# Final output scaling: three first-half pieces moved from the Vector engine to GpSimd, with a copied root and reordered stores

A Trainium2 kernel in raw Bass, reviewed for correctness before it was run.

## The reference

~~~python
import jax, jax.numpy as jnp
from jax import lax
import numpy as np
D_MODEL = 2048
BATCH = 1
SEQ = 256
DEPTH = 1
DEC_BATCH = 1
DEC_SEQ = 64
PAST_LEN = 128
CHUNK = 64
WINDOW = 128
WIN_CHUNKS = WINDOW // CHUNK
HEAD_DIM = 64
ATTN_WIDTH = D_MODEL // 2
N_Q_HEADS = ATTN_WIDTH // HEAD_DIM
N_KV_HEADS = N_Q_HEADS // 4
GQA_GROUP = N_Q_HEADS // N_KV_HEADS
KV_WIDTH = N_KV_HEADS * HEAD_DIM
POOL_WINDOWS = (2, 4, 8, 16)
N_POOL_GROUPS = len(POOL_WINDOWS)
POOL_WIDTH = D_MODEL - ATTN_WIDTH
POOL_GROUP_WIDTH = POOL_WIDTH // N_POOL_GROUPS
POOL_HIST = max(POOL_WINDOWS) - 1
D_FF = 4 * D_MODEL
PLE_DIM = 256
IN_WIDTH = ATTN_WIDTH + 2 * KV_WIDTH + POOL_WIDTH + 2 * D_MODEL
NORM_EPS = 1e-6
MASK_VALUE = -1e30
kernel_name = "chunk_causal_swa_sink_pool_hybrid_step"
def rmsnorm(x, g):
    xf = x.astype(jnp.float32)
    xf = xf * lax.rsqrt(jnp.mean(xf * xf, axis=-1, keepdims=True) + NORM_EPS)
    return (xf * g.astype(jnp.float32)).astype(x.dtype)
def alibi_slopes():
    h = np.arange(1, N_Q_HEADS + 1, dtype=np.float32)
    slopes = np.power(np.float32(2.0), -8.0 * h / N_Q_HEADS).astype(np.float32)
    return jnp.asarray(slopes).reshape(N_KV_HEADS, GQA_GROUP)
def block_attn(q, k, v, q_pos, k_pos, sinks):
    s = jnp.einsum('bnqkgd,bnskd->bnkgqs', q, k).astype(jnp.float32) * (HEAD_DIM ** -0.5)
    dist = jnp.abs(q_pos[:, :, None] - k_pos[:, None, :]).astype(jnp.float32)
    s = s - alibi_slopes()[None, None, :, :, None, None] * dist[None, :, None, None]
    qc = q_pos // CHUNK
    kc = k_pos // CHUNK
    valid = ((k_pos[:, None, :] >= 0)
             & (kc[:, None, :] <= qc[:, :, None])
             & (kc[:, None, :] > qc[:, :, None] - WIN_CHUNKS))
    s = jnp.where(valid[None, :, None, None], s, MASK_VALUE)
    sink = jnp.broadcast_to(sinks.astype(jnp.float32).reshape(N_KV_HEADS, GQA_GROUP)[None, None, :, :, None, None],
                            s.shape[:-1] + (1,))
    probs = jax.nn.softmax(jnp.concatenate([s, sink], axis=-1), axis=-1)[..., :-1]
    return jnp.einsum('bnkgqs,bnskd->bnqkgd', probs.astype(v.dtype), v)
def window_attention(q, k, v, hist_k, hist_v, sinks):
    bsz, L = q.shape[0], q.shape[1]
    if hist_k is None:
        nc = L // CHUNK
        qb = q.reshape(bsz, nc, CHUNK, N_KV_HEADS, GQA_GROUP, HEAD_DIM)
        kc = k.reshape(bsz, nc, CHUNK, N_KV_HEADS, HEAD_DIM)
        vc = v.reshape(bsz, nc, CHUNK, N_KV_HEADS, HEAD_DIM)
        pad = jnp.zeros_like(kc[:, :1])
        kb = jnp.concatenate([jnp.concatenate([pad, kc[:, :-1]], axis=1), kc], axis=2)
        vb = jnp.concatenate([jnp.concatenate([pad, vc[:, :-1]], axis=1), vc], axis=2)
        q_pos = jnp.arange(L, dtype=jnp.int32).reshape(nc, CHUNK)
        k_pos = jnp.concatenate([q_pos - CHUNK, q_pos], axis=1)
        new_k, new_v = k[:, -WINDOW:], v[:, -WINDOW:]
    else:
        qb = q.reshape(bsz, 1, L, N_KV_HEADS, GQA_GROUP, HEAD_DIM)
        k_all = jnp.concatenate([hist_k, k], axis=1)
        v_all = jnp.concatenate([hist_v, v], axis=1)
        kb, vb = k_all[:, None], v_all[:, None]
        q_pos = (PAST_LEN + jnp.arange(L, dtype=jnp.int32))[None]
        k_pos = jnp.concatenate([PAST_LEN - WINDOW + jnp.arange(WINDOW, dtype=jnp.int32),
                                 q_pos[0]])[None]
        new_k, new_v = k_all[:, -WINDOW:], v_all[:, -WINDOW:]
    out = block_attn(qb, kb, vb, q_pos, k_pos, sinks)
    return out.reshape(bsz, L, ATTN_WIDTH), new_k, new_v
def pool_mix(u, hist, pos0):
    L = u.shape[1]
    xp = jnp.concatenate([hist, u], axis=1).astype(jnp.float32)
    cs = jnp.concatenate([jnp.zeros_like(xp[:, :1]), jnp.cumsum(xp, axis=1)], axis=1)
    pos = pos0 + jnp.arange(L, dtype=jnp.int32)
    parts = []
    for g, w in enumerate(POOL_WINDOWS):
        sl = slice(g * POOL_GROUP_WIDTH, (g + 1) * POOL_GROUP_WIDTH)
        total = cs[:, POOL_HIST + 1:, sl] - cs[:, POOL_HIST + 1 - w:POOL_HIST + 1 - w + L, sl]
        cnt = jnp.minimum(w, pos + 1).astype(jnp.float32)
        parts.append(total / cnt[None, :, None])
    mean = jnp.concatenate(parts, axis=-1)
    return (mean - u.astype(jnp.float32)).astype(u.dtype)
def trunk_layer(h, p, hist_k, hist_v, hist_u, pos0, lw):
    bsz, L, _ = h.shape
    n1 = rmsnorm(h, lw['g_mix'])
    z = n1 @ lw['w_in']
    o = np.cumsum([0, ATTN_WIDTH, KV_WIDTH, KV_WIDTH, POOL_WIDTH, D_MODEL, D_MODEL])
    q = z[..., o[0]:o[1]].reshape(bsz, L, N_Q_HEADS, HEAD_DIM)
    k = z[..., o[1]:o[2]].reshape(bsz, L, N_KV_HEADS, HEAD_DIM)
    v = z[..., o[2]:o[3]].reshape(bsz, L, N_KV_HEADS, HEAD_DIM)
    u = z[..., o[3]:o[4]]
    g_a = z[..., o[4]:o[5]]
    g_b = z[..., o[5]:o[6]]
    a, new_k, new_v = window_attention(q, k, v, hist_k, hist_v, lw['sinks'])
    a = a @ lw['w_branch_a']
    if hist_u is None:
        hist_u = jnp.zeros((bsz, POOL_HIST, POOL_WIDTH), u.dtype)
        new_u = u[:, -POOL_HIST:]
    else:
        new_u = jnp.concatenate([hist_u, u], axis=1)[:, -POOL_HIST:]
    d = pool_mix(u, hist_u, pos0).reshape(bsz, L, N_POOL_GROUPS, POOL_GROUP_WIDTH)
    d = jnp.einsum('blgc,gce->blge', d, lw['pool_group_w']).reshape(bsz, L, POOL_WIDTH)
    b = (d * lw['pool_scale']) @ lw['w_branch_b']
    m = jax.nn.sigmoid(g_a) * a + jax.nn.sigmoid(g_b) * b
    h = h + m @ lw['w_out']
    hid = rmsnorm(h, lw['g_mlp']) @ lw['w_up']
    h = h + jnp.square(jax.nn.relu(hid)) @ lw['w_down']
    gate = jax.nn.sigmoid(rmsnorm(h, lw['g_ple']) @ lw['w_ple_gate'])
    e = rmsnorm((p @ lw['w_ple_proj']).astype(h.dtype), lw['g_ple_post'])
    h = h + gate * e
    return h, new_k, new_v, new_u
def setup_inputs(seed: int = 0) -> dict:
    key = jax.random.key(seed)
    ks = jax.random.split(key, 24)
    nrm = lambda k, shape, s=1.0: (jax.random.normal(k, shape, jnp.float32) * s)
    gain = lambda k, shape: 1.0 + 0.1 * jax.random.normal(k, shape, jnp.float32)
    return {
        'x_prompt': nrm(ks[0], (BATCH, SEQ, D_MODEL)),
        'x_sample': nrm(ks[1], (DEC_BATCH, DEC_SEQ, D_MODEL)),
        'cache_k': nrm(ks[2], (DEPTH, DEC_BATCH, WINDOW, N_KV_HEADS, HEAD_DIM)),
        'cache_v': nrm(ks[3], (DEPTH, DEC_BATCH, WINDOW, N_KV_HEADS, HEAD_DIM)),
        'state_pool': nrm(ks[4], (DEPTH, DEC_BATCH, POOL_HIST, POOL_WIDTH)),
        'p_prompt': nrm(ks[5], (DEPTH, BATCH, SEQ, PLE_DIM)),
        'p_sample': nrm(ks[6], (DEPTH, DEC_BATCH, DEC_SEQ, PLE_DIM)),
        'g_mix': gain(ks[7], (DEPTH, D_MODEL)),
        'w_in': nrm(ks[8], (DEPTH, D_MODEL, IN_WIDTH), D_MODEL ** -0.5),
        'attn_sinks': nrm(ks[9], (DEPTH, N_Q_HEADS), 0.5),
        'w_branch_a': nrm(ks[10], (DEPTH, ATTN_WIDTH, D_MODEL), ATTN_WIDTH ** -0.5),
        'pool_group_w': nrm(ks[11], (DEPTH, N_POOL_GROUPS, POOL_GROUP_WIDTH, POOL_GROUP_WIDTH), POOL_GROUP_WIDTH ** -0.5),
        'pool_scale': gain(ks[12], (DEPTH, POOL_WIDTH)),
        'w_branch_b': nrm(ks[13], (DEPTH, POOL_WIDTH, D_MODEL), POOL_WIDTH ** -0.5),
        'w_out': nrm(ks[14], (DEPTH, D_MODEL, D_MODEL), D_MODEL ** -0.5),
        'g_mlp': gain(ks[15], (DEPTH, D_MODEL)),
        'w_up': nrm(ks[16], (DEPTH, D_MODEL, D_FF), D_MODEL ** -0.5),
        'w_down': nrm(ks[17], (DEPTH, D_FF, D_MODEL), D_FF ** -0.5),
        'g_ple': gain(ks[18], (DEPTH, D_MODEL)),
        'w_ple_gate': nrm(ks[19], (DEPTH, D_MODEL, D_MODEL), D_MODEL ** -0.5),
        'w_ple_proj': nrm(ks[20], (DEPTH, PLE_DIM, D_MODEL), PLE_DIM ** -0.5),
        'g_ple_post': gain(ks[21], (DEPTH, D_MODEL)),
        'g_final': gain(ks[22], (D_MODEL,)),
    }
def reference(x_prompt, x_sample, cache_k, cache_v, state_pool, p_prompt, p_sample,
              g_mix, w_in, attn_sinks, w_branch_a, pool_group_w, pool_scale, w_branch_b,
              w_out, g_mlp, w_up, w_down, g_ple, w_ple_gate, w_ple_proj, g_ple_post, g_final):
    hp, hs = x_prompt, x_sample
    kp_l, vp_l, up_l, ksl, vsl, usl = [], [], [], [], [], []
    for i in range(DEPTH):
        lw = {'g_mix': g_mix[i], 'w_in': w_in[i], 'sinks': attn_sinks[i],
              'w_branch_a': w_branch_a[i], 'pool_group_w': pool_group_w[i],
              'pool_scale': pool_scale[i], 'w_branch_b': w_branch_b[i], 'w_out': w_out[i],
              'g_mlp': g_mlp[i], 'w_up': w_up[i], 'w_down': w_down[i], 'g_ple': g_ple[i],
              'w_ple_gate': w_ple_gate[i], 'w_ple_proj': w_ple_proj[i], 'g_ple_post': g_ple_post[i]}
        hp, kp, vp, up = trunk_layer(hp, p_prompt[i], None, None, None, 0, lw)
        hs, kk, vv, uu = trunk_layer(hs, p_sample[i], cache_k[i], cache_v[i], state_pool[i], PAST_LEN, lw)
        kp_l.append(kp); vp_l.append(vp); up_l.append(up)
        ksl.append(kk); vsl.append(vv); usl.append(uu)
    y_prompt = rmsnorm(hp, g_final)
    y_sample = rmsnorm(hs, g_final)
    new_k_prompt = jnp.stack(kp_l, 0)
    new_v_prompt = jnp.stack(vp_l, 0)
    new_pool_prompt = jnp.stack(up_l, 0)
    new_k_sample = jnp.stack(ksl, 0)
    new_v_sample = jnp.stack(vsl, 0)
    new_pool_sample = jnp.stack(usl, 0)
    return (y_prompt, y_sample, new_k_prompt, new_v_prompt, new_pool_prompt,
            new_k_sample, new_v_sample, new_pool_sample)
_drawn_inputs = setup_inputs
def setup_inputs(seed=0):
    import zlib
    import numpy as np
    out = dict(_drawn_inputs(seed))
    spreads = {}
    factors = {'attn_sinks': 8.0, 'g_ple': 4.642}
    for name, (base, spread) in spreads.items():
        noise = np.random.default_rng([zlib.crc32(name.encode()), seed]).standard_normal(out[name].shape)
        drawn = base * np.exp(spread * noise) if base else spread * noise
        out[name] = __import__('jax').numpy.asarray(drawn.astype(out[name].dtype))
    for name, factor in factors.items():
        out[name] = (out[name] * factor).astype(out[name].dtype)
    return out
~~~

## The kernel before

This version passed the check below.

Parts that the change does not touch are left out, as marked.

~~~python
from contextlib import ExitStack, contextmanager
import concourse.bass as bass
from concourse import mybir
ALU = mybir.AluOpType
ACT = mybir.ActivationFunctionType
AX = mybir.AxisListType
F32 = mybir.dt.float32
F32R = mybir.dt.float32r
P = 128
D = 2048
SEQ, DEC = 256, 64
T = DEC + SEQ
CHUNK = 64
HD = 64
NH, NKV = 16, 4
FF = 4 * D
PLE = 256
POOL_W = (16, 8, 4, 2)
HIST = max(POOL_W) - 1
EPS = 1e-6
MASK = -1e30
KD = D // P
KA = KD // 2
KP = PLE // P
NPAIR = NKV * HD // P
QPP = KA // NPAIR
FB = 4
KF = FF // P // FB
TILES = 16
UNIT = TILES * P
HALF = UNIT // 2
RAW = 4
SPLIT = 4
BANKS = 4
AHEAD = 2
SPLIT_AFTER = 4
U_FIRST = 0
U_KV = U_FIRST + 1
U_Q = U_KV + 2 * NPAIR
U_U = U_Q + KA
U_POOL = U_U + KA
U_MIX = U_POOL + 1
MIX = 6
U_OUT = U_MIX + KA * MIX
U_P0 = U_OUT + KD
U_MLP = U_P0 + 1
U_LAST = U_MLP + (FB - 1) * 2 * KF
U_GATE = U_LAST + 2 * KF
UNITS = U_GATE + KD
C_U = U_U - U_KV
C_POOL = C_U + KA
C_MIX = C_POOL + KA
C_OUT = C_MIX + KA * 8
C_P0 = C_OUT + KD
C_MLP = C_P0 + KD // 2
C_LAST = C_MLP + (FB - 1) * 2 * KF
C_GATE = C_LAST + 2 * KF
assert RAW == 4 and not any(c % BANKS for c in (C_U, C_POOL, C_MIX, C_OUT, C_P0, C_MLP, C_LAST, C_GATE))
STORED_FIRST = U_LAST - 1
def stored(u):
    return STORED_FIRST if u == U_FIRST else u - 1 if u < U_LAST else u
KX = 3 * CHUNK + SEQ
NB = T // CHUNK
KEYS = 2 * CHUNK
def window(b):
    return 0 if b == 0 else CHUNK * (b + 1)
PL = 2 * HIST + T
PL_S, PL_P = HIST, 2 * HIST + DEC
GROUPS = [(b, p) for p in range(NPAIR) for b in range(NB)]
NG = len(GROUPS)
STEPS = NG + 3
PAIR = QPP * CHUNK
assert PAIR == QPP // 2 * KEYS and NG % 2 == 0
U_STEP = U_Q + QPP
assert U_STEP + STEPS - 1 == U_POOL
DOUBLINGS = [POOL_W[c * P * len(POOL_W) // (KA * P)].bit_length() - 1 for c in range(KA)]
C_OWN = KA // 2
DOUBLED = [sum(DOUBLINGS[:c + 1]) for c in range(KA)]
@contextmanager
def fours(eng, first, end):
    with eng.Fori(0, (end - first) // 4, 1) as k:
        yield k * 4 + first
PARTS = ((0, T // 2), (T // 2, T))
LASTS = (KD - 2, KD - 1)
NLAST = len(LASTS)
TP = T // 2
NB_LAST = 2
X_PARTS = 8
HALVED = 3
WARM = 8
FIRST_PIECES = (0, HALF // 2, HALF)
SUM_AT = 12
Y_PIECES = ((0, 1), (1, 2), *((c, c + 2) for c in range(2, KD, 2)))
SUM_IN_LAST = 6
def small_ready(eng, used, full, u, n, o):
    if o % 4 == 3:
        eng.wait_ge(used, 2 * u + o // 4 + 1)
    else:
        eng.wait_ge(full, 6 * n + 3 * (o // 4) + o % 4 + 1)
def encoder_step(nc, x, cache_k, cache_v, hist, p_in, weights, gains, post_scale, sinks, alibi,
                 inv_count, ident_in, y, kv_prompt, kv_sample, pool_out):
    ctx = ExitStack()
    with ctx:
        def sb(name, cols, dt=F32, on=ctx):
            return on.enter_context(nc.sbuf_tensor(name, [P, cols], dt))
        def psum(name):
            return ctx.enter_context(nc.psum_tensor(name, [P, 512], F32))
        def sem(name):
            return ctx.enter_context(nc.semaphore(name))
        raw = sb("raw", RAW * UNIT)
        w_hi = sb("w_hi", SPLIT * HALF, F32R)
        w_lo = sb("w_lo", SPLIT * HALF, F32R)
        xa = sb("xa", 2 * KD * T, F32R)
        xa_hi, xa_lo = xa[:, 0:KD * T], xa[:, KD * T:2 * KD * T]
        xa_both = xa[:, :].rearrange("p (s c t) -> p s c t", s=2, c=KD)
        h = sb("h", KD * T)
        kx = h[:, KA * T:KA * T + NPAIR * KX]
        vx = h[:, KA * T + NPAIR * KX:KA * T + 2 * NPAIR * KX]
        with ExitStack() as first:
# ... lines 120 to 160 left out
        G_MIX, G_MLP, G_PLE, G_POST, G_FIN = range(5)
# ... lines 162 to 179 left out
        sm_ps = ctx.enter_context(nc.psum_tensor("sm_ps", [P, 2 * 512], F32))
# ... lines 181 to 184 left out
        spill = nc.dram_tensor("e_spill", (P, KA * T), F32, kind="Internal").ap()
# ... lines 186 to 232 left out
        at_t, at_tc = sem("at_t"), sem("at_tc")
        at_o = sem("at_o")
        at_h, at_l = sem("at_h"), sem("at_l")
        ms = sem("ms")
        mv = sem("mv")
        ml = sem("ml")
        fh, fl = sem("fh"), sem("fl")
        fs, fa = sem("fs"), sem("fa")
        hc = sem("hc")
        zero = sem("zero")
        eh, el = sem("eh"), sem("el")
        e_s, e_add = sem("e_s"), sem("e_add")
        uh, ul = sem("uh"), sem("ul")
        gs = sem("gs")
        gv = sem("gv")
        last_sq = sem("last_sq")
        spread = sem("spread")
        yv = sem("yv")
        half_set, last_root = sem("half_set"), sem("last_root")
        part_pre, part_gate = sem("part_pre"), sem("part_gate")
        part_mul, part_sum = sem("part_mul"), sem("part_sum")
        part_sq, part_add = sem("part_sq"), sem("part_add")
        part_out, part_low_in = sem("part_out"), sem("part_low_in")
        y_out_b = sem("y_out_b")
        CONSTS = 16 * (8 + 4 * NPAIR)
        block = ctx.enter_context(nc.Block())
        def y_part(t, part, c, end):
            a, z = PARTS[part]
            return t[:, :].rearrange("p (c t) -> p c t", c=KD)[:, c:end, a:z]
        @block.sync
        def _(sp):
            def load(u, stored_at, slot):
                nc.sync.dma_start(raw[:, slot * UNIT:(slot + 1) * UNIT],
                                  weights[bass.ds(stored_at * P, P), :]).then_inc(raw_in[slot], 16)
            def load_part(u, a, z, done):
                at = stored(u) * P
                nc.sync.dma_start(raw[:, u * UNIT + a:u * UNIT + z], weights[at:at + P, a:z]).then_inc(done, 16)
            def load_x(i):
                n = KD * T // X_PARTS
                nc.sync.dma_start(h[:, i * n:(i + 1) * n], x[:, i * n:(i + 1) * n]).then_inc(x_in[i], 16)
            for a, z, done in zip(FIRST_PIECES, (*FIRST_PIECES[1:], UNIT), (quarter_in, first_in[0], raw_in[0])):
                load_part(U_FIRST, a, z, done)
            load_x(0)
            load_x(1)
            load_part(1, 0, HALF, first_in[1])
            for i in range(2, 5):
                load_x(i)
            load_part(1, HALF, UNIT, raw_in[1])
            for i in range(5, X_PARTS):
# ... lines 282 to 296 left out
            for n in range(4):
                side, odd = divmod(n, 2)
                to, of = (slice(h * CHUNK, (h + 1) * CHUNK) for h in (odd, side))
                nc.sync.dma_start(sink_in[to, side * KA:(side + 1) * KA], sinks[of, :]).then_inc(const_in, 16)
            sp.wait_ge(used, 2)
            load(RAW, stored(RAW), 0)
            for u in range(RAW + 1, 2 * RAW):
                sp.wait_ge(lo_done, 2 * (u - RAW))
                load(u, stored(u), u % RAW)
            sp.wait_ge(ev_dve, KA // 2)
            sp.wait_ge(ev_act, KA // 2)
            nc.sync.dma_start(spill, e_first[:, :]).then_inc(spilled, 16)
            tail_at = U_LAST - (U_LAST - RAW) % RAW
            with fours(sp, 2 * RAW, tail_at) as u:
                for s in range(RAW):
                    sp.wait_ge(lo_done, 2 * u + (2 * s - 2 * RAW))
                    load(u + s, u + (s - 1), s)
            for u in range(tail_at, U_LAST):
                sp.wait_ge(lo_done, 2 * (u - RAW))
                load(u, stored(u), u % RAW)
            with fours(sp, U_LAST, UNITS) as u:
                for s in range(RAW):
                    sp.wait_ge(lo_done, 2 * u + (2 * s - 2 * RAW))
                    load(u + s, u + s, (U_LAST + s) % RAW)
            def store(part, i, done):
                c, end = Y_PIECES[i]
                sp.wait_ge(yv, part * len(Y_PIECES) + i + 1)
                nc.sync.dma_start(y_part(y, part, c, end), y_part(h, part, c, end)).then_inc(done, 16)
            for i in range(len(Y_PIECES)):
                store(0, i, y_out)
            for i in range(1, len(Y_PIECES), 2):
                store(1, i, y_out)
            sp.wait_ge(y_out, 16 * (len(Y_PIECES) + len(Y_PIECES) // 2))
        @block.gpsimd
        def _(pool):
            nc.gpsimd.memset(odd_sum, 0.0).then_inc(xodd, 1)
            for n in range(KD // 2):
                pool.wait_ge(xs, 2 * n + 2)
                pool.wait_ge(xodd, n + 1)
                nc.gpsimd.tensor_tensor(odd_sum, odd_sum, x_square(2 * n + 1), ALU.add).then_inc(xodd, 1)
            pool.wait_ge(xodd, KD // 2 + 1)
            def embedding_square(n, src, square):
                if n:
                    pool.wait_ge(e_add, n)
                nc.gpsimd.tensor_tensor(square[:, :], src, src, ALU.mult).then_inc(e_s, 1)
                pool.wait_ge(e_s, n + 1)
                nc.gpsimd.tensor_tensor(esum[:, :], esum[:, :], square[:, :], ALU.add).then_inc(e_add, 1)
            pool.wait_ge(ml, 2)
            pool.wait_ge(taken, U_Q - U_KV)
            for c in range(KA):
                if c % 2:
                    pool.wait_ge(ev_act, c // 2 + 1)
                else:
                    pool.wait_ge(ev_dve, c // 2 + 1)
                embedding_square(c, e_first[:, tt(c)], e_sq_first)
            pool.wait_ge(const_in, CONSTS)
            for n in range(4):
                if n:
                    pool.wait_ge(sink_done, n)
                side, odd = divmod(n, 2)
                rows = slice(odd * CHUNK, (odd + 1) * CHUNK)
# ... lines 358 to 361 left out
            def probabilities(g):
                pool.wait_ge(at_r, g + 1)
                pg = prob[:, (g % 3) * QPP * KEYS:(g % 3 + 1) * QPP * KEYS].rearrange("p (c k) -> p c k", c=QPP)
                of = rec[:, g * QPP:(g + 1) * QPP].unsqueeze(2).broadcast_to([P, QPP, KEYS])
                nc.gpsimd.tensor_tensor(pg, pg, of, ALU.mult).then_inc(at_p, 1)
            pool.wait_ge(sink_done, 4)
            for g in range(U_U - U_STEP - 1):
                probabilities(g)
            n = 0
            for c in range(KA):
# ... lines 372 to 374 left out
                    continue
                src = pline[:, (c % 2) * PL:(c % 2 + 1) * PL]
                pool.wait_ge(line_a, c + 1)
                pool.wait_ge(taken, C_U + c + 1)
                for k in range(DOUBLINGS[c]):
                    s = 1 << k
                    if k == 0 and c >= 2:
                        pool.wait_ge(p_d, 2 * c - 2)
                    if k == 1 and c:
                        pool.wait_ge(p_d, 2 * c)
                    dst = pacc[:, (n % 2) * PL:(n % 2 + 1) * PL]
                    if n:
                        pool.wait_ge(dbl, n)
                    nc.gpsimd.tensor_tensor(dst[:, 2 * s - 1:PL], src[:, 2 * s - 1:PL], src[:, s - 1:PL - s],
                                            ALU.add).then_inc(dbl, 1)
                    n += 1
                    src = dst
                    if k == min(2, DOUBLINGS[c]) - 1 and U_U - U_STEP - 1 + c < NG:
                        probabilities(U_U - U_STEP - 1 + c)
            for c in range(KA):
                pool.wait_ge(taken, C_P0 + c + 1)
                embedding_square(KA + c, e[:, tt(c)], e_sq)
            nc.gpsimd.memset(minus_half[:, :], -0.5).then_inc(half_set, 1)
            pool.wait_ge(half_set, 1)
            for part in range(2):
                cols = slice(part * NB_LAST, (part + 1) * NB_LAST)
                pool.wait_ge(n_var, 5 + part)
                nc.gpsimd.tensor_tensor(last_r[:, cols], last_var[:, cols], minus_half[:, cols],
                                        ALU.pow).then_inc(last_root, 1)
        @block.tensor
        def _(pe):
            def unit(u, parity, chunk, bank, depth, x_hi, x_lo, moving=None, ready=None, inner=False, spare={}):
                for t in range(TILES):
                    o, k = divmod(t, depth)
                    half = t // 8
                    if t % 8 == 0:
                        pe.wait_ge(lo_done, 2 * u + (half - 1))
                    if k == 0 and o not in spare and not (isinstance(chunk, int) and chunk + o < BANKS):
                        pe.wait_ge(taken, chunk + (o - BANKS + 1))
                    if ready:
                        ready(o, k)
                    at = (2 * parity + half) * HALF + (t % 8) * P
                    out = spare.get(o, acc[(bank + o) % BANKS])[:, 0:T]
                    m = moving(o, k) if moving else k
                    nc.tensor.matmul(out, w_hi[:, at:at + P], x_hi[:, m * T:(m + 1) * T], start=k == 0, stop=False)
                    nc.tensor.matmul(out, w_hi[:, at:at + P], x_lo[:, m * T:(m + 1) * T], start=False, stop=False)
                    mm = nc.tensor.matmul(out, w_lo[:, at:at + P], x_hi[:, m * T:(m + 1) * T],
                                          start=False, stop=k == depth - 1)
                    if t % 8 == 7:
                        mm.then_inc(used, 1)
                    elif inner and k == depth - 1:
                        mm.then_inc(full, 1)
            def partition_sum(n, *sources):
                if n >= 2:
# ... lines 429 to 500 left out
            for u in range(U_KV, U_STEP):
                unit(u, u % 2, u - U_KV, (u - U_KV) % BANKS, KD, xa_hi, xa_lo,
                     ready=(lambda o, k: pe.wait_ge(xl, k + 1)) if u == U_KV else None)
                if u == U_KV + 2:
                    pe.wait_ge(ev_act, KA // 2)
# ... lines 506 to 533 left out
            with fours(pe, U_OUT, U_P0) as u:
                for s in range(4):
                    unit(u + s, (U_OUT + s) % 2, u + (s + C_OUT - U_OUT), s, KD, xb_hi, xb_lo,
                         ready=(lambda o, k: pe.wait_ge(ml, 2 + k + 1)) if s == 0 else None)
            def embed(u, chunk):
                unit(u, u % 2, chunk, 0, KP, p_hi, p_lo, moving=lambda o, k: k,
# ... lines 540 to 542 left out
            def up_down(u0, c0, n, at, between=None):
                with fours(pe, 0, KF) as i:
                    for s in range(4):
                        unit(i + u0 + s, (at + s) % 2, i + c0 + s, s, KD, xa_hi, xa_lo,
                             ready=(lambda o, k: pe.wait_ge(fl, k + 1)) if s == 0 else None)
                if between:
                    between()
                with fours(pe, 0, KF) as i:
                    for s in range(4):
                        unit(i + u0 + (KF + s), (at + s) % 2, i + c0 + (KF + s), s, KF, xb_hi, xb_lo,
                             ready=(lambda o, k: pe.wait_ge(ul, n + (2 + k + 1))) if s == 0 else None)
            with pe.Fori(0, FB - 1, 1) as b:
                up_down(b * (2 * KF) + U_MLP, b * (2 * KF) + C_MLP, b * KF, U_MLP)
# ... lines 556 to 560 left out
            for s in range(4):
                gate(U_GATE, s, (lambda o, k: pe.wait_ge(fl, KD + k + 1)) if s == 0 else None)
                if s == 0:
                    split_sum(3)
# ... lines 565 to 593 left out
            def fillers(n):
                for i in range(n):
                    nc.tensor.matmul(acc[LASTS[0] % BANKS][:, :], w_hi[:, 0:P], xa_hi[:, 0:4 * P], start=True, stop=True)
            def token_sums(bank, src, at, first, last):
                for i, new in enumerate((0, TP - P)):
                    mm = nc.tensor.matmul(bank[:, i:i + 1], src[:, at + new:at + new + P], ones[:, 0:1],
                                          start=first and (i == 0 or last), stop=last and (i == 1 or first))
                return mm
            def spread_root(bank, part):
                pe.wait_ge(last_root, part + 1)
                for i, (new, end) in enumerate(((0, P), (P, TP))):
# ... lines 605 to 608 left out
            def first_sum():
                pe.wait_ge(part_add, NLAST)
                token_sums(m_ps, sumsq, 0, True, True).then_inc(n_mm, 1)
            for c in LASTS:
# ... lines 613 to 628 left out
        def _(act):
# ... lines 630 to 681 left out
            for c in range(KD):
                if c >= 4:
                    act.wait_ge(*((xodd, c // 2) if c % 2 else (xadd, c // 2 - 1)))
                nc.scalar.activation(x_square(c), h[:, tt(c)], ACT.Square).then_inc(xs, 1)
                if c == SPLIT_AFTER:
# ... lines 687 to 703 left out
            for n, bank in enumerate((s_ps, t_ps, o_ps)):
                act.wait_ge(v_tr, n + 1)
                m = min(4, NB * NPAIR - 4 * n) * P
                nc.scalar.activation(vt[:, 4 * n * P:4 * n * P + m], bank[:, 0:m], ACT.Copy).then_inc(v_copy, 1)
            def moves(i):
                if i % 2 == 0 and 0 <= i - 4 < NG:
# ... lines 710 to 801 left out
            def square(n, parity):
                act.wait_ge(fa, n + 1)
                nc.scalar.activation(duo(sq, parity), duo(tv, parity), ACT.Square).then_inc(fs, 1)
            def out_chunks(first, end):
                with fours(act, first, end) as i:
                    for s in range(4):
# ... lines 808 to 817 left out
            root(1, sumsq, r)
            def up(u0, c0, n, at, first=0, end=KF):
                with fours(act, first, end) as i:
                    for s in range(4):
# ... lines 822 to 835 left out
            act.wait_ge(ul, 2 + FB * KF)
            def last_down(first, end):
                with fours(act, first, end) as i:
                    for s in range(4):
# ... lines 840 to 864 left out
                gate(c, c % 2)
            def part_gated(n, c, part):
                act.wait_ge(part_pre, n + 1)
                nc.scalar.activation(half(tv, c % 2, part), half(tv, c % 2, part), ACT.Sigmoid).then_inc(part_gate, 1)
                act.wait_ge(part_sum, n + 1)
                if n == 2 * NLAST - 1:
                    nc.scalar.activation(half(sq, c % 2, part), half(tv, c % 2, part), ACT.Square).then_inc(last_sq, 1)
                elif c != LASTS[-1]:
                    nc.scalar.activation(half(sq, c % 2, part), half(tv, c % 2, part), ACT.Square).then_inc(part_sq, 1)
                nc.scalar.activation(half(h, c, part), half(tv, c % 2, part), ACT.Copy,
                                     scale=gain(G_FIN, c)).then_inc(part_out, 1)
            def mean_square(part, bank):
                act.wait_ge(n_mm, 5 + part)
                nc.scalar.activation(last_var[:, part * NB_LAST:(part + 1) * NB_LAST], bank[:, 0:NB_LAST], ACT.Copy,
                                     bias=EPS, scale=1.0 / D).then_inc(n_var, 1)
            act.wait_ge(fa, 2 + 2 * KD + LASTS[0])
            n = 0
            for part, bank in enumerate((m_ps, t_ps)):
                for c in LASTS:
                    part_gated(n, c, part)
                    n += 1
                mean_square(part, bank)
            for i in range(0, len(Y_PIECES), 2):
                c, end = Y_PIECES[i]
                act.wait_ge(yv, len(Y_PIECES) + i + 1)
                nc.scalar.dma_start(y_part(y, 1, c, end), y_part(h, 1, c, end)).then_inc(y_out_b, 16)
            act.wait_ge(y_out_b, 16 * (len(Y_PIECES) // 2 + 1))
        @block.vector
        def _(dve):
            def split(u, at, halves=range(2)):
                for half in halves:
                    dve.wait_ge(hi_done, 2 * u + (half - 1))
                    dst = (2 * (at % 2) + half) * HALF
                    src = (at % RAW) * UNIT + half * HALF
                    nc.vector.tensor_tensor(w_lo[:, dst:dst + HALF], raw[:, src:src + HALF],
                                            w_hi[:, dst:dst + HALF], ALU.subtract).then_inc(lo_done, 1)
            def ahead(u, at, halves=range(2)):
                split(u + AHEAD, at + AHEAD, halves)
            def factor(n, var, out, cols=T):
                inverse_root(n, var, out, cols)
                newton(n, var, out, cols)
            def inverse_root(n, var, out, cols=T):
                dve.wait_ge(n_mm, n + 1)
                nc.vector.tensor_scalar(var[:, 0:cols], sums[n % 2][:, 0:cols], 1.0 / D, EPS,
                                        ALU.mult, ALU.add).then_inc(n_var, 1)
                dve.wait_ge(n_std, n + 1)
                nc.vector.reciprocal(out[:, 0:cols], out[:, 0:cols]).then_inc(n_r, 1)
            def newton(n, var, out, cols=T):
                v, f = var[:, 0:cols], out[:, 0:cols]
                dve.wait_ge(n_r, 4 * n + 1)
                nc.vector.tensor_tensor(v, v, f, ALU.mult).then_inc(n_r, 1)
                dve.wait_ge(n_r, 4 * n + 2)
                nc.vector.scalar_tensor_tensor(out=v, in0=v, scalar=-0.5, in1=f,
                                               op0=ALU.mult, op1=ALU.mult).then_inc(n_r, 1)
                dve.wait_ge(n_r, 4 * n + 3)
                nc.vector.scalar_tensor_tensor(out=f, in0=v, scalar=1.5, in1=f,
                                               op0=ALU.add, op1=ALU.mult).then_inc(n_r, 1)
                dve.wait_ge(n_r, 4 * n + 4)
            def part_low(n, of):
# ... lines 924 to 942 left out
            def low(c):
                dve.wait_ge(xh, c + 1)
                nc.vector.scalar_tensor_tensor(out=xa_lo[:, tt(c)], in0=h[:, tt(c)], scalar=gain(G_MIX, c),
                                               in1=xa_hi[:, tt(c)], op0=ALU.mult, op1=ALU.subtract).then_inc(xl, 1)
            evict_first(0)
            evict_first(2)
# ... lines 949 to 974 left out
            for n, line in enumerate((kx, vx)):
                for p in range(NPAIR):
# ... lines 977 to 980 left out
                    nc.vector.tensor_tensor(line[:, at + 3 * CHUNK:at + KX], acc[u][:, DEC:T], r[:, DEC:T],
                                            ALU.mult).then_inc(taken, 1)
                    if u == 0:
                        ahead(U_KV + 2, U_KV + 2, [1])
# ... lines 985 to 998 left out
            def queries(u):
                dve.wait_ge(used, 2 * u + 2)
                two, odd = divmod(u - U_Q, 2)
                nc.vector.tensor_tensor(
                    q[:, two * 2 * T:(two + 1) * 2 * T].rearrange("p (b o t) -> p b o t", b=NB, o=2)[:, :, odd, :],
                    acc[(u - U_KV) % BANKS][:, 0:T].rearrange("p (b t) -> p b t", b=NB),
                    r[:, :].rearrange("p (b t) -> p b t", b=NB), ALU.mult).then_inc(taken, 1)
                ahead(u, u, [0])
                denominators(u - U_STEP - 1)
# ... lines 1008 to 1010 left out
            def step(i):
# ... lines 1012 to 1020 left out
                if i < NG:
# ... lines 1022 to 1028 left out
                    nc.vector.scalar_tensor_tensor(
# ... lines 1030 to 1032 left out
                        in1=bias[:, p * QPP * KEYS:(p + 1) * QPP * KEYS].rearrange("p (s k) -> p s k", s=2),
                        op0=ALU.mult, op1=ALU.add).then_inc(at_s, 1)
                    dve.wait_ge(at_s, i + 1)
                    if b == 1:
# ... lines 1037 to 1042 left out
            def pool_mean(c):
# ... lines 1044 to 1056 left out
                nc.vector.tensor_tensor(pfix[:, :], sums[:, PL_P:PL_P + HIST], icnt[:, g * HIST:(g + 1) * HIST],
                                        ALU.mult).then_inc(p_d, 1)
                dve.wait_ge(p_d, 2 * c + 1)
                nc.vector.tensor_tensor(out[:, DEC:DEC + HIST], pfix[:, :], line[:, PL_P:PL_P + HIST],
# ... lines 1061 to 1082 left out
            for u in range(U_U, U_POOL):
# ... lines 1084 to 1089 left out
                nc.vector.tensor_tensor(line[:, PL_S:PL_S + DEC], ps[:, 0:DEC], r[:, 0:DEC], ALU.mult)
                nc.vector.tensor_tensor(line[:, PL_P:PL], ps[:, DEC:T], r[:, DEC:T], ALU.mult).then_inc(taken, 1)
                if 0 < c <= C_OWN:
                    pool_mean(c - 1)
# ... lines 1094 to 1106 left out
            for c in range(KA):
# ... lines 1108 to 1115 left out
                nc.vector.scalar_tensor_tensor(out=b_lo[:, tt(c)], in0=of[:, 0:T],
                                               scalar=pscale[:, c:c + 1], in1=b_hi[:, tt(c)], op0=ALU.mult, op1=ALU.subtract).then_inc(taken, 1)
            ahead(U_POOL, U_POOL)
            step(STEPS - 1)
            with dve.Fori(0, KA // 2, 1) as jj:
                for g in range(2):
# ... lines 1122 to 1125 left out
                    for s in range(4):
                        dve.wait_ge(used, 2 * u + (2 * s + 2))
                        nc.vector.tensor_tensor(sg[:, tt(s)], acc[s][:, 0:T], r[:, :], ALU.mult).then_inc(taken, 1)
                        ahead(u + s, at + s)
                    for s in range(2):
                        dve.wait_ge(used, 2 * u + (2 * 4 + s + 1))
                        dve.wait_ge(ms, j * 4 + (s + 1))
                        nc.vector.tensor_tensor(sg[:, tt(s)], acc[s][:, 0:T], sg[:, tt(s)], ALU.mult).then_inc(taken, 1)
                    ahead(u + 4, at + 4)
                    for s in range(2):
                        dve.wait_ge(used, 2 * u + (2 * 5 + s + 1))
                        dve.wait_ge(ms, j * 4 + (2 + s + 1))
                        nc.vector.tensor_tensor(sg[:, tt(2 + s)], acc[2 + s][:, 0:T], sg[:, tt(2 + s)],
                                                ALU.mult).then_inc(taken, 1)
                        dve.wait_ge(taken, c0 + (6 + s + 1))
                        m = bass.ds((j * 2 + s) * T, T)
# ... lines 1142 to 1145 left out
                    ahead(u + 5, at + 5)
            def residual(c, bank, out):
                nc.vector.tensor_tensor(out, h[:, tt(c)], acc[bank][:, 0:T], ALU.add).then_inc(taken, 1)
            def finish(n, c, g, high, low, parity):
                dve.wait_ge(fh, n + 1)
                nc.vector.scalar_tensor_tensor(out=low[:, tt(c)], in0=duo(tv, parity), scalar=gain(g, c),
                                               in1=high[:, tt(c)], op0=ALU.mult, op1=ALU.subtract).then_inc(fl, 1)
                add_square(n, parity)
            def add_square(n, parity):
# ... lines 1155 to 1158 left out
            dve.wait_ge(h_in, 16)
            def out_chunks(first, end):
                with fours(dve, first, end) as i:
                    for s in range(4):
# ... lines 1163 to 1184 left out
            clear_sum(1)
            def up(u0, c0, n, at, first=0, end=KF):
                with fours(dve, first, end) as i:
                    for s in range(4):
                        dve.wait_ge(used, 2 * i + 2 * u0 + (2 * s + 2))
                        nc.vector.scalar_tensor_tensor(out=duo(tv, s % 2), in0=acc[s][:, 0:T], scalar=0.0,
                                                       in1=r[:, :], op0=ALU.max, op1=ALU.mult).then_inc(taken, 1)
                        ahead(i + u0 + s, at + s)
                        dve.wait_ge(uh, i + n + (s + 1))
# ... lines 1194 to 1205 left out
            up(U_LAST, C_LAST, (FB - 1) * KF, U_LAST, SUM_AT, KF)
            def last_down(first, end):
                with fours(dve, first, end) as i:
                    for s in range(4):
# ... lines 1210 to 1222 left out
            clear_sum(2)
            def ple_chunk(n, bank, between=None):
                parity = bank % 2
                dve.wait_ge(hc, n + (2 * KD + 1))
                dve.wait_ge(used, 2 * n + (2 * U_GATE + 2))
                nc.vector.tensor_tensor(duo(tv, parity), acc[bank][:, 0:T], r[:, :], ALU.mult).then_inc(taken, 1)
                if between:
                    between()
                nc.vector.scalar_tensor_tensor(out=ple[:, :], in0=e[:, tt(n)], scalar=gain(G_POST, n), in1=re[:, :],
                                               op0=ALU.mult, op1=ALU.mult).then_inc(gv, 1)
                dve.wait_ge(gv, 3 * n + 1)
                dve.wait_ge(gs, n + 1)
                nc.vector.tensor_tensor(ple[:, :], ple[:, :], duo(tv, parity), ALU.mult).then_inc(gv, 1)
                dve.wait_ge(gv, 3 * n + 2)
                nc.vector.tensor_tensor(duo(tv, parity), h[:, tt(n)], ple[:, :], ALU.add).then_inc(gv, 1)
# ... lines 1238 to 1246 left out
            for i, c in enumerate(LASTS):
                nc.vector.scalar_tensor_tensor(out=sg[:, tt(i)], in0=e[:, tt(c)], scalar=gain(G_POST, c), in1=re[:, :],
                                               op0=ALU.mult, op1=ALU.mult).then_inc(gv, 1)
            def order(c, part):
                return part * NLAST + LASTS.index(c)
            def part_evict(c, part, between=None):
# ... lines 1253 to 1263 left out
                if part == 1:
# ... lines 1265 to 1267 left out
                    dve.wait_ge(part_low_in, LASTS.index(c) + 1)
                nc.vector.tensor_tensor(to, to, r[:, a:z], ALU.mult).then_inc(part_pre, 1)
            def part_product(c, part):
                n = order(c, part)
                dve.wait_ge(gv, 3 * LASTS[0] + LASTS.index(c) + 1)
                dve.wait_ge(part_gate, n + 1)
                own = half(sg, LASTS.index(c), part)
                nc.vector.tensor_tensor(own, own, half(tv, c % 2, part), ALU.mult).then_inc(part_mul, 1)
            def part_chunk(c, part):
                n = order(c, part)
                dve.wait_ge(part_mul, n + 1)
                nc.vector.tensor_tensor(half(tv, c % 2, part), half(h, c, part), half(sg, LASTS.index(c), part),
                                        ALU.add).then_inc(part_sum, 1)
            def part_square(part):
                n = order(LASTS[-1], part)
                of = half(tv, LASTS[-1] % 2, part)
                dve.wait_ge(part_sum, n + 1)
                nc.vector.tensor_tensor(half(sq, LASTS[-1] % 2, part), of, of, ALU.mult).then_inc(last_sq, 1)
            def part_total(c, part):
                if c == LASTS[-1]:
                    dve.wait_ge(last_sq, part + 1)
                    dve.wait_ge(part_add, part * NLAST + NLAST - 1)
                else:
                    dve.wait_ge(part_sq, part * (NLAST - 1) + LASTS.index(c) + 1)
                    dve.wait_ge(fa, 2 + 2 * KD + LASTS[0])
                own = half(sumsq, 0, part)
                nc.vector.tensor_tensor(own, own, half(sq, c % 2, part), ALU.add).then_inc(part_add, 1)
            def scaled(part, bank, i):
                c, end = Y_PIECES[i]
                if end > LASTS[0]:
                    dve.wait_ge(part_out, (part + 1) * NLAST)
                if i == 0:
                    dve.wait_ge(hc, 2 * KD + LASTS[0] + 2)
                    dve.wait_ge(spread, part + 1)
                by = bank[:, 0:TP].unsqueeze(1).broadcast_to([P, end - c, TP])
                nc.vector.tensor_tensor(y_part(h, part, c, end), y_part(h, part, c, end), by, ALU.mult).then_inc(yv, 1)
            first, last = LASTS
            part_evict(first, 0)
            part_product(first, 0)
            part_chunk(first, 0)
            part_total(first, 0)
            part_evict(last, 0)
            part_product(last, 0)
            part_chunk(last, 0)
            part_square(0)
            part_total(last, 0)
            part_evict(first, 1)
            part_product(first, 1)
            part_chunk(first, 1)
            part_evict(last, 1, lambda i: scaled(0, s_ps, i))
            part_total(first, 1)
            part_product(last, 1)
            scaled(0, s_ps, 2)
            part_chunk(last, 1)
            for i in range(3, len(Y_PIECES)):
                scaled(0, s_ps, i)
            for i in range(len(Y_PIECES)):
                scaled(1, o_ps, i)
def _tiles(w, np):
    i, o = w.shape
    return w.reshape(i // P, P, o // P, P).transpose(2, 1, 0, 3)
def _units(w, np):
    t = _tiles(w, np)
    per = TILES // t.shape[2]
    n = t.shape[0] // per
    return t.reshape(n, per, P, t.shape[2], P).transpose(0, 2, 1, 3, 4).reshape(n, P, UNIT)
def kernel(**inputs):
    import numpy as np
    import concourse.bacc as bacc
    from concourse.bass_utils import run_bass_kernel_spmd
    a = {k: np.asarray(v) for k, v in inputs.items()}
    heads = [8 * p + 4 * s + c for p in range(NPAIR) for c in range(QPP) for s in range(2)]
    qcols = np.concatenate([np.arange(hd * HD, (hd + 1) * HD) for hd in heads])
    width = KA * P // len(POOL_W)
    pcols = np.arange(KA * P).reshape(len(POOL_W), width)[::-1].ravel()
    w_in = a["w_in"][0]
    o = np.cumsum([0, NH * HD, NKV * HD, NKV * HD, KA * P, D, D])
    part = [w_in[:, o[n]:o[n + 1]] for n in range(6)]
    ga, gb = _units(part[4], np), _units(part[5], np)
# ... lines 1347 to 1393 left out
    for name, v in arrays.items():
        v = np.ascontiguousarray(v)
        sent[f"in_{name}"] = v
        args[name] = nc.dram_tensor(f"in_{name}", v.shape, mybir.dt.from_np(v.dtype), kind="ExternalInput").ap()
    for name, shape in outs.items():
        args[name] = nc.dram_tensor(f"out_{name}", shape, F32, kind="ExternalOutput").ap()
# ... lines 1400 to 1411 left out
~~~

## The change

The last step multiplies each piece of `h` by the spread inverse root and stores it to `y`. The change takes three of the nine first-half pieces off the Vector engine and gives them to GpSimd, which is mostly idle by then. GpSimd cannot read PSUM, so the Vector engine first copies the spread root from `s_ps` into the first half of `r`, which both engines then use. The store order and the `yv` thresholds follow the new split, so second-half scaling can start sooner.

~~~diff
--- before.py
+++ after.py
@@ -91,8 +91,10 @@
 FIRST_PIECES = (0, HALF // 2, HALF)
 SUM_AT = 12
 Y_PIECES = ((0, 1), (1, 2), *((c, c + 2) for c in range(2, KD, 2)))
 SUM_IN_LAST = 6
+POOL_PIECES = (6, 7, 8)
+STORE_ORDER = (0, 1, 2, 6, 3, 4, 7, 5, 8)
 def small_ready(eng, used, full, u, n, o):
     if o % 4 == 3:
         eng.wait_ge(used, 2 * u + o // 4 + 1)
     else:
@@ -253,8 +255,9 @@
         part_mul, part_sum = sem("part_mul"), sem("part_sum")
         part_sq, part_add = sem("part_sq"), sem("part_add")
         part_out, part_low_in = sem("part_out"), sem("part_low_in")
         y_out_b = sem("y_out_b")
+        r_copied, y_pool = sem("r_copied"), sem("y_pool")
         CONSTS = 16 * (8 + 4 * NPAIR)
         block = ctx.enter_context(nc.Block())
         def y_part(t, part, c, end):
             a, z = PARTS[part]
@@ -319,11 +322,16 @@
                     sp.wait_ge(lo_done, 2 * u + (2 * s - 2 * RAW))
                     load(u + s, u + s, (U_LAST + s) % RAW)
             def store(part, i, done):
                 c, end = Y_PIECES[i]
-                sp.wait_ge(yv, part * len(Y_PIECES) + i + 1)
+                if part:
+                    sp.wait_ge(yv, POOL_PIECES[0] + i + 1)
+                elif i in POOL_PIECES:
+                    sp.wait_ge(y_pool, i - POOL_PIECES[0] + 1)
+                else:
+                    sp.wait_ge(yv, i + 1)
                 nc.sync.dma_start(y_part(y, part, c, end), y_part(h, part, c, end)).then_inc(done, 16)
-            for i in range(len(Y_PIECES)):
+            for i in STORE_ORDER:
                 store(0, i, y_out)
             for i in range(1, len(Y_PIECES), 2):
                 store(1, i, y_out)
             sp.wait_ge(y_out, 16 * (len(Y_PIECES) + len(Y_PIECES) // 2))
@@ -395,13 +403,21 @@
                 pool.wait_ge(taken, C_P0 + c + 1)
                 embedding_square(KA + c, e[:, tt(c)], e_sq)
             nc.gpsimd.memset(minus_half[:, :], -0.5).then_inc(half_set, 1)
             pool.wait_ge(half_set, 1)
-            for part in range(2):
+            def root_of(part):
                 cols = slice(part * NB_LAST, (part + 1) * NB_LAST)
                 pool.wait_ge(n_var, 5 + part)
                 nc.gpsimd.tensor_tensor(last_r[:, cols], last_var[:, cols], minus_half[:, cols],
                                         ALU.pow).then_inc(last_root, 1)
+            root_of(0)
+            pool.wait_ge(r_copied, 1)
+            pool.wait_ge(part_out, NLAST)
+            for i in POOL_PIECES:
+                c, end = Y_PIECES[i]
+                by = r[:, 0:TP].unsqueeze(1).broadcast_to([P, end - c, TP])
+                nc.gpsimd.tensor_tensor(y_part(h, 0, c, end), y_part(h, 0, c, end), by, ALU.mult).then_inc(y_pool, 1)
+            root_of(1)
         @block.tensor
         def _(pe):
             def unit(u, parity, chunk, bank, depth, x_hi, x_lo, moving=None, ready=None, inner=False, spare={}):
                 for t in range(TILES):
@@ -885,9 +901,9 @@
                     n += 1
                 mean_square(part, bank)
             for i in range(0, len(Y_PIECES), 2):
                 c, end = Y_PIECES[i]
-                act.wait_ge(yv, len(Y_PIECES) + i + 1)
+                act.wait_ge(yv, POOL_PIECES[0] + i + 1)
                 nc.scalar.dma_start(y_part(y, 1, c, end), y_part(h, 1, c, end)).then_inc(y_out_b, 16)
             act.wait_ge(y_out_b, 16 * (len(Y_PIECES) // 2 + 1))
         @block.vector
         def _(dve):
@@ -1298,9 +1314,12 @@
                     dve.wait_ge(part_out, (part + 1) * NLAST)
                 if i == 0:
                     dve.wait_ge(hc, 2 * KD + LASTS[0] + 2)
                     dve.wait_ge(spread, part + 1)
-                by = bank[:, 0:TP].unsqueeze(1).broadcast_to([P, end - c, TP])
+                    if part == 0:
+                        nc.vector.tensor_copy(r[:, 0:TP], bank[:, 0:TP]).then_inc(r_copied, 1)
+                        dve.wait_ge(r_copied, 1)
+                by = (bank if part else r)[:, 0:TP].unsqueeze(1).broadcast_to([P, end - c, TP])
                 nc.vector.tensor_tensor(y_part(h, part, c, end), y_part(h, part, c, end), by, ALU.mult).then_inc(yv, 1)
             first, last = LASTS
             part_evict(first, 0)
             part_product(first, 0)
@@ -1318,9 +1337,9 @@
             part_total(first, 1)
             part_product(last, 1)
             scaled(0, s_ps, 2)
             part_chunk(last, 1)
-            for i in range(3, len(Y_PIECES)):
+            for i in range(3, POOL_PIECES[0]):
                 scaled(0, s_ps, i)
             for i in range(len(Y_PIECES)):
                 scaled(1, o_ps, i)
 def _tiles(w, np):
~~~

## The check

The check is the build for the chip, then a run in the instruction-level simulator with its race detector on. The run must end, and the outputs must be finite and agree with the reference within bounds. The ways it can end:

A. it passes
B. a data race: two accesses to the same memory (SBUF, PSUM or DRAM) that nothing orders, a PSUM bank conflict among them
C. a semaphore race: a wait that different increments can meet, or an increment or clear that is not ordered with a wait and can change what the wait sees
D. deadlock or hang: instructions wait on each other for ever, whether the build finds the cycle, the simulator stops, or the run times out
E. NaN or inf turns up in an output or on the way
F. wrong values: finite, but they differ from the reference by more than the check allows
G. a read of memory that was never written or still holds another tile's data, or an access out of bounds
H. the build refuses the kernel: no space, an operand or instruction that the hardware rules do not allow, or a check of the builder such as low-precision accumulation
I. the chip stops the program with an error

## The review, before the run

**`r[:, 0:TP]`, a live buffer written again (least trusted place).** The new `tensor_copy(r[:, 0:TP], bank[:, 0:TP])` overwrites the inverse root of the PLE norm. The visible readers left at this stage are the `part_evict` multiplies by `r[:, a:z]`.
- The two part 0 evictions come earlier in the Vector stream. Each is followed by `part_product`, which waits for `part_gate`; ACT raises that only after `part_pre`. Both reads are therefore finished.
- `part_evict(last, 1, ...)` runs around the copy but reads columns 160..320 (`PARTS[1]`). The copy writes 0..160.
- ACT's `root` and the Newton steps wrote `r` long before, behind `n_std` and `n_r`.
- Some `part_evict` lines are omitted. No visible line suggests a first-half read there.

**Read after write on `r`.** The Vector engine follows the copy with `dve.wait_ge(r_copied, 1)`. GpSimd has `pool.wait_ge(r_copied, 1)`. There is one increment in total and no later write to `r`.

**`h` on GpSimd.** `POOL_PIECES` are chunks 10..11, 12..13 and 14..15, tokens 0..159.
- ACT wrote chunks 10..13. GpSimd has no `hc` wait of its own, but the Vector engine waits `hc >= 2 * KD + LASTS[0] + 2` = 48 and `spread >= 1` before the copy that raises `r_copied`. The order is transitive.
- Chunks 14 and 15 are covered by `pool.wait_ge(part_out, NLAST)`. ACT raises `part_out` in the order (14,0), (15,0), (14,1), (15,1), so 2 means exactly the two first halves.
- Vector writes pieces 0..5 of part 0 and all of part 1. ACT writes part 1 of chunks 14 and 15. All are disjoint from GpSimd's columns. The earlier version already stored part 0 while part 1 was being scaled, so interleaved halves are nothing new.

**Counts.** Part 0 on the Vector engine now makes 6 `yv` increments: 0 and 1 through the `between` callback, 2 explicitly, and 3..5 from `range(3, POOL_PIECES[0])`. Part 1 adds 9, for 15.
- SP part 1 waits for 6+i+1, that is 8, 10, 12, 14. ACT waits for 7, 9, 11, 13, 15. Each names its own piece.
- SP part 0 waits for `yv` 1..6 and `y_pool` 1..3. `y_pool` has one writer and rises in piece order.
- `STORE_ORDER` holds each of 0..8 once, so `y_out` still totals 16·13 and `y_out_b` 16·5.

**Deadlock.** GpSimd now does `root_of(0)`, the three multiplies, then `root_of(1)`.
- `r_copied` needs `spread` 1, which needs `last_root` 1, which `root_of(0)` has already given.
- `part_out` 2 needs only part 0 work.
- Nothing before the Vector copy or the part 0 gates needs `last_root` 2. The second root comes later, but the chain has no cycle. SP blocks no engine that feeds it.

**PSUM.** The copy reads `s_ps` after `spread >= 1`, as the old multiplies did. The part 1 sums and root use `t_ps` and `o_ps`. As the Trainium skill's PSUM page requires, GpSimd touches no PSUM: its operands are `h` and `r`.

**Shapes and build.** `by` is `[P, 2, 160]` with a zero-step middle dim, matching `y_part(h, 0, c, end)`. GpSimd already multiplies in place with a broadcast operand in `probabilities`. No new memory is allocated and only two semaphores are added. The omitted declarations hide the total, but the visible count gives no sign of reaching the 256 on the core, of which some are reserved.

**Numerics.** An fp32 copy followed by the same fp32 product leaves the values unchanged. `r[:, 0:TP]` is fully written before use.

Chances: A 92%, B 3%, C 1%, D 1%, E 0.5%, F 1%, G 0.5%, H 0.8%, I 0.2%.
Forecast: A

## The result

The version passed the check. It also gave the right result on a Trainium2 chip.

## An earlier try

An earlier version of this change failed with a data race:

~~~text
PsumBankConflict: PSUM bank conflict (core 0): Activation READ(sm_ps) and the earlier DVE READ(sm_ps) both use PSUM bank 4, partitions 0-31, and nothing orders them: the earlier instruction is DVE instruction #1175 and engine Activation is only synchronized with DVE instructions through #1173. Two engines may not access one 2048-byte PSUM bank within the same 32-partition quadrant at the same time, reads included and whether or not their bytes overlap (here partitions 0-127 on DVE and 0-127 on Activation): the bank is one single-ported RAM per partition and the hardware does not arbitrate. On trn2 the NEFF runs to completion and NRT reports TRAINIUM_NC_ERROR_TYPE_PSUM_COLLISION (NRT_EXEC_COMPLETED_WITH_ERR, code 1004), a colliding read can return corrupted data and a colliding Activation or DVE write is mostly dropped; measured for every pairing of a PE write, an Activation read or write and a DVE read or write in one block, clean across quadrants and across banks. Order the two with a semaphore wait, or put them on different banks. (neuron-cc's scheduler fences such pairs, in a pass concourse does not run; Tile serializes the accesses to each PSUM bank.)
[cut]
~~~

From that version to this one:

~~~diff
--- before.py
+++ after.py
@@ -893,21 +893,18 @@
                 act.wait_ge(n_mm, 5 + part)
                 nc.scalar.activation(last_var[:, part * NB_LAST:(part + 1) * NB_LAST], bank[:, 0:NB_LAST], ACT.Copy,
                                      bias=EPS, scale=1.0 / D).then_inc(n_var, 1)
             act.wait_ge(fa, 2 + 2 * KD + LASTS[0])
             n = 0
             for part, bank in enumerate((m_ps, t_ps)):
                 for c in LASTS:
                     part_gated(n, c, part)
                     n += 1
-                    if n == NLAST + 1:
-                        act.wait_ge(spread, 1)
-                        nc.scalar.activation(r[:, 0:TP], s_ps[:, 0:TP], ACT.Copy).then_inc(r_copied, 1)
                 mean_square(part, bank)
             for i in range(0, len(Y_PIECES), 2):
                 c, end = Y_PIECES[i]
                 act.wait_ge(yv, POOL_PIECES[0] + i + 1)
                 nc.scalar.dma_start(y_part(y, 1, c, end), y_part(h, 1, c, end)).then_inc(y_out_b, 16)
             act.wait_ge(y_out_b, 16 * (len(Y_PIECES) // 2 + 1))
         @block.vector
         def _(dve):
             def split(u, at, halves=range(2)):
@@ -1312,19 +1309,22 @@
                 own = half(sumsq, 0, part)
                 nc.vector.tensor_tensor(own, own, half(sq, c % 2, part), ALU.add).then_inc(part_add, 1)
             def scaled(part, bank, i):
                 c, end = Y_PIECES[i]
                 if end > LASTS[0]:
                     dve.wait_ge(part_out, (part + 1) * NLAST)
                 if i == 0:
                     dve.wait_ge(hc, 2 * KD + LASTS[0] + 2)
                     dve.wait_ge(spread, part + 1)
-                by = bank[:, 0:TP].unsqueeze(1).broadcast_to([P, end - c, TP])
+                    if part == 0:
+                        nc.vector.tensor_copy(r[:, 0:TP], bank[:, 0:TP]).then_inc(r_copied, 1)
+                        dve.wait_ge(r_copied, 1)
+                by = (bank if part else r)[:, 0:TP].unsqueeze(1).broadcast_to([P, end - c, TP])
                 nc.vector.tensor_tensor(y_part(h, part, c, end), y_part(h, part, c, end), by, ALU.mult).then_inc(yv, 1)
             first, last = LASTS
             part_evict(first, 0)
             part_product(first, 0)
             part_chunk(first, 0)
             part_total(first, 0)
             part_evict(last, 0)
             part_product(last, 0)
             part_chunk(last, 0)
~~~

## Which parts matter

Each of these was run through the same check:

- the change without its part at lines 404 to 404 (from `@block.tensor`) of the kernel before: deadlocked ("DeadlockException: Deadlock detected! / simulate(): machine quiescent with 49 timeline(s) still parked — deadlock: /   core 0 I-220: parked on SemWait { wait: SyncWait { sync_type: semaphore, id: 190, ant_name: Some("yv"), wait_mode: sem_ge_imm, wait_value: Some(1), wait_reg: None }, receive_overhead_ns: 0 }")

## Why

**The bank of `s_ps`.** The earlier try decides this place. There the ACT stream made the copy, with `nc.scalar.activation(r[:, 0:TP], s_ps[:, 0:TP], ACT.Copy)`, while the Vector engine still took `by = bank[:, 0:TP]` from `s_ps` in its own multiplies. The detector reported an Activation read and a Vector read of `sm_ps`, bank 4, with nothing ordering them. Waiting for `spread` orders both readers after the PE write, but it does not order the readers with each other.

The final version gives the copy to the Vector engine: `nc.vector.tensor_copy(r[:, 0:TP], bank[:, 0:TP]).then_inc(r_copied, 1)`. The part 0 multiplies then read `r`. In the visible part 0 scaling, only the Vector engine now reads `s_ps`. The message does not name the source line of the Vector instruction. That it was one of the `scaled` multiplies, and that bank 4 of `sm_ps` is the one `s_ps` names, are inferences from the diff, since the line that defines `s_ps` is not printed.

**`r` as the shared copy.** The copy writes tokens 0 to 159. The one multiply by the old `r` still due at that point is the tail of `part_evict(last, 1, ...)`, which reads `r[:, a:z]` with `PARTS[1]`, tokens 160 to 319. Copying all `T` columns would have overwritten that operand (not run).

The Vector engine waits on its own copy with `dve.wait_ge(r_copied, 1)`. The skill's VectorE page measures that consecutive Vector operations with no semaphore can read stale data, so this wait is needed. GpSimd waits on the same count, and there is only one increment.

**`h` on GpSimd.** Pieces 6, 7 and 8 are chunks 10 to 15.
- Chunks 10 to 13 are covered through `r_copied`, because the Vector engine waits for `hc` 48 before the copy.
- Chunks 14 and 15 are covered by `pool.wait_ge(part_out, NLAST)`. ACT raises `part_out` for both part 0 halves first, so 2 means exactly those two.
- A count of 1 would not name ACT's write of chunk 15. That write also precedes `mean_square(0)` in the ACT stream, whose `n_var` GpSimd awaits in `root_of(0)`, so whether a count of 1 would fail is open (not run).
- The part 0 stores of these pieces wait on `y_pool`.

**Counts on `yv`.** The Vector engine raises it 6 times in part 0 and 9 times in part 1, 15 in all. The new thresholds `POOL_PIECES[0] + i + 1` run from 7 to 15. The old `len(Y_PIECES) + i + 1` would have asked for up to 18, and the waits above 15 could never be met (not run).

**Order inside GpSimd.** `root_of(0)` stands before `pool.wait_ge(r_copied, 1)`. The copy needs `spread` 1. The PE's `spread_root` first waits for `last_root` 1, which `root_of(0)` raises.

The run without the part before `@block.tensor` shows that this part carries the chain. `root_of` is then defined and never called, so `last_root` stays at 0. In code order the PE stops at `pe.wait_ge(last_root, part + 1)` and the Vector engine at `dve.wait_ge(spread, part + 1)`. The wait on `yv` at 1, which the message names, is never met. Placing the `r_copied` wait ahead of `root_of(0)` would close a real cycle over the same steps (not run).

`root_of(1)` follows the three multiplies. Nothing those multiplies need waits for `last_root` 2, and the Vector engine never waits for `y_pool`, so this order only postpones the second root.

**Not settled.** The run with the part left out removes both roots and all three multiplies together. It does not test the `r_copied` or `part_out` waits singly. Some lines of `part_evict` and `spread_root` are not printed, and no timing is shown.

## On a chip

This version also gave the right result on a Trainium2 chip, as the result states, but one right run does not exercise every interleaving of Vector, GpSimd and ACT. The skill's SBUF page says a Vector instruction with two SBUF inputs contends with a GpSimd instruction that reads SBUF, and the part 0 multiplies are now of that kind; this costs time rather than correctness, and nothing shown measures it.

## The review in hindsight

The forecast was right. The steps that decided it were the transitive order for `h` ("the Vector engine waits `hc >= 2 * KD + LASTS[0] + 2` = 48 and `spread >= 1` before the copy that raises `r_copied`"), the count of 15 on `yv`, and the observation that `root_of(0)` precedes the wait on `r_copied`. The run with the GpSimd part left out agrees with that last chain.

One step was thin. The PSUM paragraph says "The copy reads `s_ps` after `spread >= 1`, as the old multiplies did." That orders the copy after the PE write only. It does not ask whether another engine reads the same bank meanwhile, which is where the earlier try failed although it waited for `spread` too. The visible code of this stage answers the question: `mean_square` gives ACT `m_ps` and `t_ps`, and both the copy and the part 1 multiplies are on the Vector engine. The review does list `t_ps` and `o_ps`, but for part 1 sums and root, not as a check on who shares the bank of `s_ps`.

## What to carry to other kernels

When a PSUM value is copied out so that another engine can use it, list every engine that reads or writes that bank during the copy. Two reads from different engines in the same quadrant of the bank can collide as well, and a shared wait on the producer does not order them. Letting the engine that already reads the bank make the copy, then reading the SBUF copy in all the part 0 multiplies, removed the conflict here. When work moves between engines, recount every threshold on the old semaphore, and keep whatever raises the start of the chain ahead of the new wait.
